# Unrolled VectorE layer loop, a separate opening order for the first feed-forward phase, narrower bank waits before the first Strassen-type units, and HGRN2 scores spread over the next projection

A Trainium2 kernel in raw Bass, reviewed for correctness before it was run.

## The reference

~~~python
import jax, jax.numpy as jnp
from jax import lax
import numpy as np
D_MODEL = 1024
BATCH = 1
SEQ = 512
DEPTH = 2
CHUNK = 64
D_FF = 2816
SSD_WIDTH = D_MODEL // 2
SSD_HEAD_DIM = 64
SSD_HEADS = SSD_WIDTH // SSD_HEAD_DIM
SSD_GROUPS = 2
SSD_STATE = 64
SSD_CONV = 4
SSD_CONV_DIM = SSD_WIDTH + 2 * SSD_GROUPS * SSD_STATE
HG_WIDTH = D_MODEL - SSD_WIDTH
HG_HEADS = 8
HG_VAL_HEAD = HG_WIDTH // HG_HEADS
HG_KEY_HEAD = 64
HG_KEY_DIM = HG_HEADS * HG_KEY_HEAD
HG_CHUNK = 16
D_MIX = SSD_WIDTH + HG_WIDTH
D_PROJ = SSD_WIDTH + SSD_CONV_DIM + SSD_HEADS + 2 * HG_KEY_DIM + 2 * HG_WIDTH
NORM_EPS = 1e-6
kernel_name = "hymba_ssd_hgrn2_macaron_trunk"
def rmsnorm(x, w):
    xf = x.astype(jnp.float32)
    xf = xf * lax.rsqrt(jnp.mean(xf * xf, axis=-1, keepdims=True) + NORM_EPS)
    return (xf * w.astype(jnp.float32)).astype(x.dtype)
def swiglu(h, w_gate, w_up, w_down):
    return (jax.nn.silu(h @ w_gate) * (h @ w_up)) @ w_down
def chunk_state_scan(decay, contrib):
    decay_t = jnp.moveaxis(decay, 1, 0)
    contrib_t = jnp.moveaxis(contrib, 1, 0)
    def step(state, inp):
        d, c = inp
        return d * state + c, state
    _, prev = lax.scan(step, jnp.zeros_like(contrib_t[0]), (decay_t, contrib_t))
    return jnp.moveaxis(prev, 0, 1)
def causal_depthwise_conv(u, w, b):
    L = u.shape[1]
    upad = jnp.pad(u, ((0, 0), (SSD_CONV - 1, 0), (0, 0)))
    out = sum(upad[:, k:k + L] * w[k] for k in range(SSD_CONV))
    return out + b
def ssd_mixer(z, xbc_raw, dt_raw, conv_w, conv_b, dt_bias, a_log, d_skip, norm_w):
    Bsz, L, _ = z.shape
    nc = L // CHUNK
    R = SSD_HEADS // SSD_GROUPS
    xbc = jax.nn.silu(causal_depthwise_conv(xbc_raw, conv_w, conv_b))
    xs, Bm, Cm = jnp.split(xbc, [SSD_WIDTH, SSD_WIDTH + SSD_GROUPS * SSD_STATE], axis=-1)
    dt = jax.nn.softplus(dt_raw + dt_bias)
    A = -jnp.exp(a_log).reshape(SSD_GROUPS, R)
    xs = xs.reshape(Bsz, nc, CHUNK, SSD_GROUPS, R, SSD_HEAD_DIM)
    Bm = Bm.reshape(Bsz, nc, CHUNK, SSD_GROUPS, SSD_STATE)
    Cm = Cm.reshape(Bsz, nc, CHUNK, SSD_GROUPS, SSD_STATE)
    dt = dt.reshape(Bsz, nc, CHUNK, SSD_GROUPS, R)
    x_dt = xs * dt[..., None]
    a_cum = jnp.cumsum(dt * A, axis=2)
    causal = jnp.tril(jnp.ones((CHUNK, CHUNK), dtype=bool))[None, None, :, :, None, None]
    seg = a_cum[:, :, :, None] - a_cum[:, :, None, :]
    decay_ts = jnp.where(causal, jnp.exp(jnp.where(causal, seg, 0.0)), 0.0)
    cb = jnp.einsum('bctgn,bcsgn->bctsg', Cm, Bm)
    y_intra = jnp.einsum('bctsg,bctsgr,bcsgrp->bctgrp', cb, decay_ts, x_dt)
    decay_end = jnp.exp(a_cum[:, :, -1:] - a_cum)
    contrib = jnp.einsum('bcsgn,bcsgr,bcsgrp->bcgrpn', Bm, decay_end, x_dt)
    chunk_decay = jnp.exp(a_cum[:, :, -1])[..., None, None]
    s_prev = chunk_state_scan(chunk_decay, contrib)
    y_inter = jnp.einsum('bctgn,bcgrpn,bctgr->bctgrp', Cm, s_prev, jnp.exp(a_cum))
    y = y_intra + y_inter + d_skip.reshape(SSD_GROUPS, R)[:, :, None] * xs
    y = y.reshape(Bsz, L, SSD_WIDTH) * jax.nn.silu(z)
    yg = y.reshape(Bsz, L, SSD_GROUPS, SSD_WIDTH // SSD_GROUPS)
    yg = yg * lax.rsqrt(jnp.mean(yg * yg, axis=-1, keepdims=True) + NORM_EPS)
    return yg.reshape(Bsz, L, SSD_WIDTH) * norm_w
def hgrn2_mixer(q_raw, f_raw, i_raw, g_raw, lb, norm_w):
    Bsz, L, _ = q_raw.shape
    nc = L // HG_CHUNK
    kshp = (Bsz, nc, HG_CHUNK, HG_HEADS, HG_KEY_HEAD)
    lbh = lb.reshape(HG_HEADS, HG_KEY_HEAD)
    a = f_raw.reshape(kshp)
    q = jax.nn.silu(q_raw).reshape(kshp)
    f = lbh + (1.0 - lbh) * jax.nn.sigmoid(a)
    logf = jnp.log(f)
    k = (1.0 - lbh) * jax.nn.sigmoid(-a)
    v = i_raw.reshape(Bsz, nc, HG_CHUNK, HG_HEADS, HG_VAL_HEAD)
    b = jnp.cumsum(logf, axis=2)
    b_last = b[:, :, -1:]
    b_ref = b[:, :, HG_CHUNK // 2 - 1:HG_CHUNK // 2]
    qe_rel = q * jnp.exp(b - b_ref)
    ke_rel = k * jnp.exp(b_ref - b)
    kd = k * jnp.exp(b_last - b)
    mask = jnp.tril(jnp.ones((HG_CHUNK, HG_CHUNK), dtype=bool))
    scores = jnp.einsum('bcthd,bcshd->bchts', qe_rel, ke_rel)
    scores = jnp.where(mask, scores, 0.0)
    o_intra = jnp.einsum('bchts,bcshv->bcthv', scores, v)
    contrib = jnp.einsum('bcshd,bcshv->bchdv', kd, v)
    decay = jnp.exp(b_last[:, :, 0])[..., None]
    s_prev = chunk_state_scan(decay, contrib)
    o_inter = jnp.einsum('bcthd,bchdv->bcthv', q * jnp.exp(b), s_prev)
    o = (o_intra + o_inter).reshape(Bsz, L, HG_HEADS, HG_VAL_HEAD)
    o = o * lax.rsqrt(jnp.mean(o * o, axis=-1, keepdims=True) + NORM_EPS) * norm_w
    o = o * jax.nn.silu(g_raw.reshape(Bsz, L, HG_HEADS, HG_VAL_HEAD))
    return o.reshape(Bsz, L, HG_WIDTH)
def setup_inputs(seed: int = 0) -> dict:
    key = jax.random.key(seed)
    ks = jax.random.split(key, 24)
    f32 = jnp.float32
    def nrm(k, shape, fan_in):
        return jax.random.normal(k, shape, f32) * (fan_in ** -0.5)
    def gain(k, shape):
        return 1.0 + 0.05 * jax.random.normal(k, shape, f32)
    u = jax.random.uniform(ks[11], (DEPTH, SSD_HEADS), f32)
    dt0 = jnp.exp(u * (jnp.log(0.1) - jnp.log(0.001)) + jnp.log(0.001))
    dt_bias = dt0 + jnp.log(-jnp.expm1(-dt0))
    return {
        "x": jax.random.normal(ks[0], (BATCH, SEQ, D_MODEL), f32),
        "ffn1_norm": gain(ks[1], (DEPTH, D_MODEL)),
        "ffn1_w_gate": nrm(ks[2], (DEPTH, D_MODEL, D_FF), D_MODEL),
        "ffn1_w_up": nrm(ks[3], (DEPTH, D_MODEL, D_FF), D_MODEL),
        "ffn1_w_down": nrm(ks[4], (DEPTH, D_FF, D_MODEL), D_FF),
        "mix_norm": gain(ks[5], (DEPTH, D_MODEL)),
        "w_in": nrm(ks[6], (DEPTH, D_MODEL, D_PROJ), D_MODEL),
        "ssd_conv_w": nrm(ks[7], (DEPTH, SSD_CONV, SSD_CONV_DIM), SSD_CONV),
        "ssd_conv_b": 0.02 * jax.random.normal(ks[8], (DEPTH, SSD_CONV_DIM), f32),
        "ssd_dt_bias": dt_bias,
        "ssd_a_log": jnp.log(jax.random.uniform(ks[9], (DEPTH, SSD_HEADS), f32, 1.0, 16.0)),
        "ssd_d": gain(ks[10], (DEPTH, SSD_HEADS)),
        "ssd_norm_w": gain(ks[12], (DEPTH, SSD_WIDTH)),
        "hg_lb_logits": 0.5 * jax.random.normal(ks[13], (DEPTH, HG_KEY_DIM), f32),
        "hg_norm_w": gain(ks[14], (DEPTH, HG_VAL_HEAD)),
        "w_out": nrm(ks[15], (DEPTH, D_MIX, D_MODEL), D_MIX),
        "ffn2_norm": gain(ks[16], (DEPTH, D_MODEL)),
        "ffn2_w_gate": nrm(ks[17], (DEPTH, D_MODEL, D_FF), D_MODEL),
        "ffn2_w_up": nrm(ks[18], (DEPTH, D_MODEL, D_FF), D_MODEL),
        "ffn2_w_down": nrm(ks[19], (DEPTH, D_FF, D_MODEL), D_FF),
        "final_norm": gain(ks[20], (D_MODEL,)),
    }
def reference(x, ffn1_norm, ffn1_w_gate, ffn1_w_up, ffn1_w_down, mix_norm, w_in,
              ssd_conv_w, ssd_conv_b, ssd_dt_bias, ssd_a_log, ssd_d, ssd_norm_w,
              hg_lb_logits, hg_norm_w, w_out, ffn2_norm, ffn2_w_gate, ffn2_w_up,
              ffn2_w_down, final_norm):
    f32 = jnp.float32
    lb_p = jax.nn.softmax(hg_lb_logits.astype(f32), axis=0)
    lower_bounds = jnp.cumsum(lb_p, axis=0) - lb_p[0]
    split_idx = list(np.cumsum([SSD_WIDTH, SSD_CONV_DIM, SSD_HEADS,
                                HG_KEY_DIM, HG_KEY_DIM, HG_WIDTH])[:])
    for l in range(DEPTH):
        x = x + 0.5 * swiglu(rmsnorm(x, ffn1_norm[l]), ffn1_w_gate[l], ffn1_w_up[l], ffn1_w_down[l])
        h = rmsnorm(x, mix_norm[l])
        proj = (h @ w_in[l]).astype(f32)
        z, xbc, dt_raw, q_raw, f_raw, i_raw, g_raw = jnp.split(proj, split_idx, axis=-1)
        y_ssd = ssd_mixer(z, xbc, dt_raw, ssd_conv_w[l].astype(f32), ssd_conv_b[l].astype(f32),
                          ssd_dt_bias[l].astype(f32), ssd_a_log[l].astype(f32),
                          ssd_d[l].astype(f32), ssd_norm_w[l].astype(f32))
        y_hg = hgrn2_mixer(q_raw, f_raw, i_raw, g_raw, lower_bounds[l], hg_norm_w[l].astype(f32))
        y = jnp.concatenate([y_ssd, y_hg], axis=-1).astype(x.dtype)
        x = x + y @ w_out[l]
        x = x + 0.5 * swiglu(rmsnorm(x, ffn2_norm[l]), ffn2_w_gate[l], ffn2_w_up[l], ffn2_w_down[l])
    return rmsnorm(x, final_norm)
_drawn_inputs = setup_inputs
def setup_inputs(seed=0):
    import zlib
    import numpy as np
    out = dict(_drawn_inputs(seed))
    spreads = {}
    factors = {'ssd_conv_b': 2.851}
    for name, (base, spread) in spreads.items():
        noise = np.random.default_rng([zlib.crc32(name.encode()), seed]).standard_normal(out[name].shape)
        drawn = base * np.exp(spread * noise) if base else spread * noise
        out[name] = __import__('jax').numpy.asarray(drawn.astype(out[name].dtype))
    for name, factor in factors.items():
        out[name] = (out[name] * factor).astype(out[name].dtype)
    return out
~~~

## The kernel before

This version passed the check below.

Parts that the change does not touch are left out, as marked.

~~~python
import numpy as np
import concourse.bass as bass
from concourse import mybir
from concourse.alu_op_type import AluOpType as ALU
from contextlib import ExitStack
F32 = mybir.dt.float32
F32R = mybir.dt.float32r
I32 = mybir.dt.int32
ACT = mybir.ActivationFunctionType
AX = mybir.AxisListType
P = 128
DEPTH = 2
T = 512
TC = T // P
D = 1024
KD = D // P
FF = 2816
NJ = FF // P
SSD_W = 512
GN = 128
NP = 4
HALF = 64
CH = 16
CT = P // CH
CREF = CH // 2 - 1
EPS = 1e-6
BIG = 8e37
MAGIC = float(0x5F3759DF - 2 ** 22 - 2 ** 30)
NS = 4
BW = KD * P
UP_BLOCKS = 2 * NJ
PLAIN = 4
UNITS = NJ - PLAIN
PARTS = [(0, 12), (12, NJ)]
PIECES = [[(0, 6), (6, 12)], [(12, 17), (17, 22)]]
HT = T // 2
KH = KD // 2
HW = KH * P
T1, T2, T4, B11, T3, B21, B22 = range(7)
TERMS = 7
B12 = 3
TERM_BANKS = (5, 7)
MOVES = (B11, T1, T2, B22, B21, T3, T4)
# ... lines 44 to 48 left out
FFN_BLOCKS = UP_BLOCKS + 2 * 2 * KD
FFN_ORDER = {}
# ... lines 51 to 58 left out
PROJ = ([("f", 0), ("f", 1), ("f", 2), ("f", 3), ("q", 0)]
# ... lines 60 to 62 left out
NPROJ = len(PROJ)
AT = {kp: n for n, kp in enumerate(PROJ)}
TURNS = [None, AT["B", 0], AT["C", 0], AT["g", 0]]
SCORES = [AT["q", 1], AT["q", 2], AT["q", 3], AT["xs", 0]]
OUTS = [AT["B", 0], AT["C", 0], AT["g", 0], AT["z", 0]]
VALUES_AFTER = 4
VALUES = 4
PBLOCKS = []
# ... lines 71 to 78 left out
MIX_ROWS = NPROJ + VALUES
# ... lines 80 to 82 left out
W = FFN2 + FFN_BLOCKS
assert W % NS == 0 and MIX0 % NS == 0 and FFN2 % NS == 0
LAST_BLOCK = {n: MIX0 + i for i, (n, _, _) in enumerate(PBLOCKS)}
VALUES0 = MIX0 + PBLOCKS.index((-1, 0, 2))
assert VALUES0 + VALUES - 1 == LAST_BLOCK[-1]
WN = 0
CW = WN + 3 * KD
CB = CW + 6 * 4
SN = CB + 6
DC = SN + NP
HN = DC + NP
DTB = HN + 1
NEGA = DTB + 8
NIN = NEGA + 8
LB = NIN
OLB = LB + NP
NCOL = OLB + NP
CONV_B, CONV_C = 4, 5
LW = BW // 2
OUT_PIECES = [(half, c) for half in range(2) for c in range(TC)]
OUT_BANKS = (0, 1, 2, 3, 4, 5, 7, 6)
OUT_FRONT, OUT_BACK = (1, 2, 5, 7), (3, 4, 6, 8)
TANHS = ([("q", 0), ("q", 1), ("cv", "B"), ("q", 2), ("cv", "C"), ("q", 3), ("g", 0)]
         + [x for p in range(NP) for x in (("cv", p), ("z", p))] + [("g", 1), ("g", 2), ("g", 3)])
DVE_STEPS = 246
CONVS = ["B", "C", 0, 1, 2, 3]
# ... lines 109 to 121 left out
def trunk_kernel(nc, x_cols, cols, first_norm, logits, lead, up1, dn1, mix, dt_in, up2, dn2, out):
    ctx = ExitStack()
    with ctx:
        def sb(name, shape, dt=F32, at=ctx):
            return at.enter_context(nc.sbuf_tensor(name, shape, dt))
        def ev(name, per=0, before=0, credit=0):
            return Event(ctx.enter_context(nc.semaphore(name)), per, before, credit)
# ... lines 129 to 143 left out
        ROW = 4 * T
# ... lines 145 to 149 left out
        REGION = S0 + 62 * 1024
# ... lines 151 to 156 left out
        HERE, THERE = (56, 0), (0, 56)
# ... lines 158 to 163 left out
        TEMP = [(HERE[c] + 48, HERE[c] + 52, 112, 116) for c in range(2)]
# ... lines 165 to 258 left out
        ps = ctx.enter_context(nc.psum_tensor("ps", [P, 8, T], F32))
# ... lines 260 to 277 left out
        DOWN, NORM = 4, 6
        MIXED = (4, 5, 1, 2, 4, 5, 7, 6)
# ... lines 280 to 330 left out
        dve_step = ctx.enter_context(nc.semaphore("dve_step"))
# ... lines 332 to 463 left out
        def _(pool):
# ... lines 465 to 498 left out
            def ffn(l, c, wb):
                def index(u):
                    return UNITS * c + u - PLAIN
                def terms_low(k):
                    pool.wait_ge(terms_high.sem, terms_high.upto(l, KH * c + k))
                    pool.tensor_tensor(tlo[c][:, k, 0:B11 * HT],
# ... lines 505 to 569 left out
        def _(act):
# ... lines 571 to 602 left out
            with act.Fori(0, DEPTH) as l:
# ... lines 604 to 611 left out
                def ffn(c, wb, k0, gain0):
# ... lines 613 to 621 left out
                    def plain_silu(j):
                        act.wait_ge(g_out.sem, g_out.upto(l, PLAIN * c + j))
                        act.activation(plain_g[c][:, j, :], plain_g[c][:, j, :], ACT.Silu)\
                            .then_inc(plain_silu_g.sem, 1)
# ... lines 626 to 842 left out
                def chunk_decays():
                    def ends(j0, j1, step=1):
                        return b[:].rearrange("p a (c j i) -> p (a c) j i", j=CT, i=CH)[:, :, j0:j1:step, CH - 1]
                    ready(f_sum, NP - 1)
                    act.activation(dq[:, :, 1:CT], ends(0, CT - 1), ACT.Exp)
# ... lines 848 to 856 left out
                for n, (kind, pr) in enumerate(PROJ):
# ... lines 858 to 879 left out
                    if n == VALUES_AFTER:
# ... lines 881 to 895 left out
                        hg_exps(1)
                    if kind == "q" and pr:
                        plain_tanh("q", pr)
                    if kind in ("B", "C"):
# ... lines 900 to 912 left out
                    if n == AT["g", 0]:
                        hg_out(2)
                        keys_copy(3)
                        for g in range(2):
                            ready(cb, g)
                            do(cb_copied, cbm[:, g].rearrange("p c t -> p (c t)"), bank(5 + g), ACT.Copy)
                        ready(score, 5)
                        for g in range(2):
                            for h in range(2):
# ... lines 922 to 939 left out
                    if n == AT["xs", 2]:
                        hg_hi(0)
                    if kind == "g" and pr:
                        plain_tanh("g", pr)
                        if pr == 2:
# ... lines 945 to 953 left out
                ffn(1, FFN2, 2 * KD, WN + 2 * KD)
            act.wait_ge(norm_sum.sem, norm_sum.upto(DEPTH, 0))
            act.activation(rt[:], bank(NORM)[:, 0:TC], ACT.Ln, scale=1.0 / D, bias=first[:, 0:1])\
               .then_inc(last_log.sem, 1)
            act.wait_ge(last_log.sem, 1)
            act.activation(rt[:], rt[:], ACT.Exp, scale=-0.5).then_inc(last_exp.sem, 1)
            act.wait_ge(norm_rms.sem, norm_rms.upto(DEPTH, 0))
            for c in range(TC):
                act.wait_ge(out_turned.sem, OUT_FRONT[c])
# ... lines 963 to 965 left out
        def _(dve):
# ... lines 967 to 1016 left out
            dve.memset(r[:, 0:T // 2], 1.0).then_inc(r_set.sem, 1)
            for e, n in ((g_out, 2), (u_out, 2), (proj_out, 3), (x_tile, 2), (tanh_used, 2)):
                for _ in range(n):
                    dve.sem_inc(e.sem, 1)
# ... lines 1021 to 1027 left out
            def first_sum(m):
                dve.wait_ge(x_sq.sem, m + 1)
                if m == 1:
                    tt(acc[:], sq8[:, 0, :], sq8[:, 1, :], ALU.add).then_inc(x_sum.sem, 1)
                elif m:
                    dve.wait_ge(x_sum.sem, m)
                    tt(acc[:], acc[:], sq8[:, m, :], ALU.add).then_inc(x_sum.sem, 1)
            dve.sem_inc(x_sum.sem, 1)
            for m in range(KD):
                low_part(0, m - KD, first[:, m:m + 1], 0)
                lead_low(m)
                if m == KD - 2:
                    dve.wait_ge(loaded.sem, 32)
                    did(tt(lt[:, 0, :], lg[:, 0, :], lg[:, 1, :], ALU.max))
                    settle()
                    tt(lg[:], lg[:], lt[:, 0:1, :].to_broadcast([P, DEPTH, NP]), ALU.subtract)\
                        .then_inc(lg_max.sem, 1)
                if m >= NS:
                    first_sum(2 * (m - NS))
                    first_sum(2 * (m - NS) + 1)
            did(dve.tensor_copy(gain1[:], first[:]))
            ahead = own.n
            with dve.Fori(0, DEPTH) as l:
                own.base, own.n = l * DVE_STEPS + ahead, 0
                dve.wait_ge(dve_step, own.base)
                dve.wait_ge(x_low.sem, x_low.upto(l, -1))
                dve.wait_ge(lg_exp.sem, 2)
                dve.tensor_copy(par[:, 0:NIN], par_all[:, l, 0:NIN]).then_inc(par_set.sem, 1)
                dve.wait_ge(par_set.sem, par_set.upto(l, 0))
                def ready(e, k=0):
                    dve.wait_ge(e.sem, e.upto(l, k))
                def made(e, ins):
                    ins.then_inc(e.sem, 1)
                def alone():
                    settle()
                    did(dve.memset(spare[:], 0.0))
                def col(c):
                    return par[:, c:c + 1]
                def gate_bounds():
                    did(ts(par[:, CW:SN], par[:, CW:SN], 0.5, None, ALU.mult))
                    did(ts(par[:, NEGA:NEGA + 8], par[:, NEGA:NEGA + 8], -1.0, None, ALU.mult))
                    did(tt(lt[:, 0, :], lg[:, 0, :], lg[:, 1, :], ALU.add))
                    settle()
                    did(dve.reciprocal(lt[:, 1, :], lt[:, 0, :]))
                    settle()
                    did(tt(lp[:], lg[:], lt[:, 1:2, :].to_broadcast([P, DEPTH, NP]), ALU.mult))
                    settle()
                    did(tt(lt[:, 2, :], lp[:, 0, :], lp[:, 1, :], ALU.add))
# ... lines 1076 to 1081 left out
                def ffn(c, wb, k0, gain0):
                    def index(u):
                        return UNITS * c + u - PLAIN
                    def gain(m):
                        return gain1[:, m:m + 1] if c == 0 else col(WN + KD + m)
                    def make_terms(k):
                        t, first_bank, second_bank = terms[c][k], bank(TERM_BANKS[0]), bank(TERM_BANKS[1])
                        b11, t3 = first_bank[:, 0:HT], first_bank[:, HT:T]
# ... lines 1090 to 1101 left out
                        made(terms_made, tt(t[:, T4, :], b21, t[:, T2, :], ALU.subtract))
                    def terms_low(k):
                        ready(mixed_high, KH * c + k)
                        made(terms_low_dve, tt(tlo[c][:, k, B11 * HT:].rearrange("p (b t) -> p b t", t=T), term_banks(),
                                               thi[c][:, k, B11 * HT:].bitcast(F32).rearrange("p (b t) -> p b t", t=T),
                                               ALU.subtract))
                    def plain_gate(j):
                        ready(blk, wb + 2 * j)
                        made(g_out, tt(plain_g[c][:, j, :], bank(j % 2), r[:], ALU.mult))
                    def plain_up(j):
                        ready(blk, wb + 2 * j + 1)
                        made(u_out, tt(plain_u[c][:, j, :], bank(2 + j % 2), r[:], ALU.mult))
                    def plain_hidden(j):
                        ready(u_out, PLAIN * c + j)
                        ready(plain_silu_g, PLAIN * c + j)
                        ready(terms_low_pool, KH * c + j)
# ... lines 1118 to 1129 left out
                    def make_sum(u, n):
                        b, v = wb + up_block(u), index(u)
                        dst = bank(sum_bank(u, n))
                        if n == 2 or u > PLAIN:
                            ready(slot_low_dve, 3 * v + n - 2)
                        if u == PARTS[1][0] + 1 and n == 0:
                            ready(x_part, KD * c + KD - 1)
                        if n == 0:
                            loaded_block(b + 1)
                            ins = tt(dst, quarter(b + 1, 0), quarter(b + 1, 1), ALU.add)
                        elif n == 1:
                            loaded_block(b)
                            ready(sum_made, 3 * v)
# ... lines 1143 to 1159 left out
                        made(unit_out, tt(upper(u)[0][:, HT:T], bank(unit_banks(u)[1])[:, 0:HT], acc[:, 0:HT], ALU.add))
                    def gate_first(u):
                        ready(unit_done, 5 * index(u) + A12)
                        ready(unit_copied, 3 * index(u))
                        made(unit_out, tt(upper(u)[0][:, 0:HT], bank(unit_banks(u)[2])[:, 0:HT], sq[:, 0:HT], ALU.add))
                    def up_second(u):
                        ready(blk, wb + up_block(u))
                        ready(unit_copied, 3 * index(u) + 1)
                        made(unit_out, tt(upper(u)[1][:, HT:T], bank(unit_banks(u)[0])[:, 0:HT], sq[:, HT:T], ALU.add))
                    def hidden_second(u):
                        gate, up = upper(u)
                        ready(silu_g, index(u))
                        ready(unit_out, 3 * index(u) + 2)
                        did(tt(up[:, HT:T], gate[:, HT:T], up[:, HT:T], ALU.mult))
                    def hidden_first(u):
                        gate, up = upper(u)
                        ready(blk, wb + up_block(u) + 1)
                        made(hid, tt(up[:, 0:HT], bank(unit_banks(u)[0])[:, 0:HT], gate[:, 0:HT], ALU.mult))
                    norm(l, 2 * c)
                    norm_copy(l, 2 * c)
                    alone()
                    make_terms(0)
                    plain_gate(0)
                    terms_low(0)
                    make_terms(1)
                    plain_up(0)
                    terms_low(1)
                    make_terms(2)
                    plain_gate(1)
                    plain_up(1)
                    terms_low(2)
                    make_terms(3)
                    plain_gate(2)
                    make_sum(PLAIN, 0)
                    terms_low(3)
                    plain_up(2)
                    make_sum(PLAIN, 1)
                    slot_low(PLAIN, 0)
                    make_sum(PLAIN, 2)
                    slot_low(PLAIN, 1)
                    slot_low(PLAIN, 2)
                    plain_gate(3)
                    plain_up(3)
                    for part, (j0, j1) in enumerate(PARTS):
                        u0 = max(j0, PLAIN)
                        for u in range(u0, j1):
                            more = u + 1 < j1
                            if more:
                                make_sum(u + 1, 0)
                            if u > u0:
                                hidden_first(u - 1)
                            if more:
                                make_sum(u + 1, 1)
# ... lines 1213 to 1256 left out
                    for m in range(KD):
                        def down(m):
                            ready(blk, wb + down_block(1, m, 1))
                            ready(x_part, KD * c + m)
                            return stt(x[:, m, :], bank(DOWN + m % 2), 0.5, x[:, m, :], ALU.mult, ALU.add)
                        residual(l, k0 + m, col(gain0 + m), down, c == 1 and m == KD - 1)
                ffn(0, 0, 0, WN)
                did(dve.memset(wg[:].rearrange("p k m -> p (k m)"), 0.0))
# ... lines 1265 to 1270 left out
                def evac(n):
# ... lines 1272 to 1274 left out
                    if kind == "f":
                        made(proj_out, tt(g2[:, p % 2, :], src, r[:], ALU.mult))
                    elif kind in ("B", "C", "xs"):
                        made(proj_out, tt(xr[:, 3:T + 3], src, r[:], ALU.mult))
                    else:
# ... lines 1280 to 1344 left out
                def by_chunks(ap):
                    return ap.rearrange("p (c i) -> p c i", i=CH)
                def hg_dist_first(p):
                    if p >= 2:
                        ready(score, 2 * p - 3)
                    ready(f_sum, p)
                    bb = by_chunks(b[:, p, :])
                    made(dist, tt(by_chunks(e1[p % 2][:]), bb,
                                  bb[:, :, CREF:CREF + 1].to_broadcast([P, T // CH, CH]), ALU.subtract))
                def hg_dist_end(p):
                    bb = by_chunks(b[:, p, :])
                    made(dist, tt(by_chunks(e4[p % 2][:]),
                                  bb[:, :, CH - 1:CH].to_broadcast([P, T // CH, CH]), bb, ALU.subtract))
                def hg_k(p):
                    ready(hexp, 4 * p)
                    made(key_mul, stt(e2[p % 2][:], km[:, p, :], col(OLB + p), e2[p % 2][:], ALU.mult, ALU.mult))
                    ready(hexp, 4 * p + 3)
                    made(key_mul, stt(e4[p % 2][:], km[:, p, :], col(OLB + p), e4[p % 2][:], ALU.mult, ALU.mult))
                def q_silu(p):
                    ready(proj_out, AT["q", p])
                    silu(("q", p), g2[:, 0, :], g2[:, 1, :])
                def hg_q(p):
                    ready(tanh_used, TANHS.index(("q", p)))
                    ready(hexp, 4 * p + 1)
                    made(query_mul, tt(e1[p % 2][:], g2[:, 1, :], e1[p % 2][:], ALU.mult))
                    ready(hexp, 4 * p + 2)
                    made(query_mul, tt(e3[p % 2][:], g2[:, 1, :], e3[p % 2][:], ALU.mult))
                def hg_tables():
                    ready(decay)
# ... lines 1374 to 1383 left out
                def by_chunk(ap, j=CT):
                    return ap.rearrange("p (c j i) -> p c j i", j=j, i=CH)
                def times(p, dst, src, table, cs, js, j=CT):
                    f = table[:, TC * p:TC * p + TC, :]
                    if j != CT:
                        f = f.rearrange("p c (g j) -> p (c g) j", j=j)
                    f = f[:, cs, js] if table is not f1[0] and table is not f1[1] else f[:, cs, :]
                    made(level, tt(by_chunk(dst, j)[:, cs, js, :], by_chunk(src, j)[:, cs, js, :],
                                   f.unsqueeze(3).to_broadcast([*f.shape, CH]), ALU.mult))
                def key_levels(p):
                    ready(key_mul, 2 * p + 1)
                    if p:
                        ready(turned, p - 1)
                    times(p, ks[:], e4[p % 2][:], to_k, slice(0, TC - 1), slice(0, CT))
                    times(p, w1[p % 2][:], e4[p % 2][:], f1[0], slice(0, TC), slice(0, CT // 2))
                    times(p, w2[p % 2][:], e4[p % 2][:], f2, slice(0, 2 * TC), slice(0, 2), 4)
# ... lines 1400 to 1639 left out
                assert own.n == DVE_STEPS, own.n
            own.base, own.n = ahead + DEPTH * DVE_STEPS, 0
            dve.wait_ge(last_log.sem, 1)
            minus_half, tmp = (bank(NORM)[:, i * TC:i * TC + TC] for i in (1, 2))
# ... lines 1644 to 1650 left out
            stt(rt[:], tmp, 1.5, rt[:], ALU.add, ALU.mult).then_inc(norm_rms.sem, 1)
            dve.wait_ge(norm_rms.sem, norm_rms.upto(DEPTH, 0))
            for c in range(TC):
                dve.wait_ge(out_turned.sem, OUT_BACK[c])
# ... lines 1655 to 1657 left out
        def _(pe):
# ... lines 1659 to 1689 left out
            for l in range(DEPTH):
                def ready(e, k=0):
                    pe.wait_ge(e.sem, e.upto(l, k))
                def norm_steps(ph, n, k):
                    if n == 0 and k in (0, KD - 1):
                        ready(x_low, KD * ph - KD + (KD - 2 if k == 0 else KD - 1))
                    if (n, k) == (0, 5):
# ... lines 1697 to 1699 left out
                def ffn(c, wb):
# ... lines 1701 to 1703 left out
                    def begin(b):
                        j, kind = b // 2, b % 2
                        free = (g_out, u_out)[kind]
                        ready(free, PLAIN * c + j - 2)
                        ready(split, wb + b)
                    def begin_lead(q):
                        jj, kind = q // 2, q % 2
                        free = (g_out, u_out)[kind]
                        ready(free, PLAIN * c + jj - 2)
                        pe.wait_ge(lead_split.sem, q + 1)
# ... lines 1714 to 1717 left out
                    def up_staggered():
                        taken = 0
                        for step in range(KD + NS - 1):
                            for q in range(NS):
                                k = step - q
                                if k == 0:
                                    if c == 0:
                                        begin_lead(q)
                                    else:
                                        begin(q)
                                        if q in (1, 2):
                                            ready(x_tile, KD + MIXED.index(3 - q))
                                if c == 0 and k == KD // 2:
                                    ready(split, wb + q)
                                if q == 0 and k < KD:
                                    ready(x_low, KD * ph - KD + k)
                                if 0 <= k < KD:
# ... lines 1735 to 1745 left out
                            last = tile_products(b % NS, k)
                        last.then_inc(blk.sem, 1)
                    def half_product(u, i, dst, start):
                        cols = slice(MOVES[i] * HT, MOVES[i] * HT + HT)
                        wh, wl = slot(whi, i), slot(wlo, i)
                        for k in range(KH):
                            s = slice(k * P, k * P + P)
                            mm(bank(dst)[:, 0:HT], wh[:, s], thi[c][:, k, cols], start=start and k == 0, stop=False,
                               skip_group_check=True)
                            mm(bank(dst)[:, 0:HT], wh[:, s], tlo[c][:, k, cols], start=False, stop=False,
                               skip_group_check=True)
                            last = mm(bank(dst)[:, 0:HT], wl[:, s], thi[c][:, k, cols], start=False, stop=k == KH - 1,
                                      skip_group_check=True)
                        last.then_inc((unit_done if i < S3 else blk).sem, 1)
                    def unit(u, before):
                        q, z, y = unit_banks(u)
                        v, b = index(u), wb + up_block(u)
                        ready(slot_low_pool, 2 * v)
                        if u == PLAIN:
                            ready(terms_low_dve, KH * c + KH - 1)
                            ready(terms_low_pool, KH * c + KH - 1)
                        if u < PLAIN + 2:
                            ready(g_out, PLAIN * c + PLAIN - 1)
                            ready(u_out, PLAIN * c + PLAIN - 1)
                        else:
                            ready(hid, index(u - 2))
                        half_product(u, A11, q, True)
                        if before is not None:
                            unit_end(before)
                        ready(slot_low_dve, 3 * v)
                        if u >= PLAIN + 2:
                            ready(unit_out, 3 * (v - 2))
                        half_product(u, S1, z, True)
                        ready(slot_low_dve, 3 * v + 1)
                        ready(unit_copied, 3 * v)
                        half_product(u, S2, q, False)
                        ready(slot_low_dve, 3 * v + 2)
                        ready(unit_copied, 3 * v + 1)
                        half_product(u, S4, z, False)
                        ready(slot_low_pool, 2 * v + 1)
                        if u >= PLAIN + 2:
                            ready(unit_out, 3 * (v - 2) + 1)
                        half_product(u, A12, y, True)
                        ready(split, b)
                        ready(unit_copied, 3 * v + 2)
                        half_product(u, S3, q, False)
                    def unit_end(u):
                        ready(split, wb + up_block(u) + 1)
                        ready(unit_out, 3 * index(u) + 2)
                        half_product(u, A22, unit_banks(u)[0], False)
                    def down(part, m, before):
                        j0, j1 = PARTS[part]
                        if part == 0 and m >= 2:
                            ready(x_part, KD * c + m - 2)
                        if part == 1:
                            if m < 2:
                                ready(x_part, KD * c + KD - 2 + m)
                            else:
                                ready(x_tile, KD * ph + m - 2)
                        for i, (k0, k1) in enumerate(PIECES[part]):
                            w = wb + down_block(part, m, i)
                            ready(split, w)
                            for j in range(k0, k1):
                                if m == 0 and j < PLAIN:
                                    ready(plain_low, PLAIN * c + j)
                                elif m == 0:
                                    ready(hid_low, index(j))
                                last = products(bank(DOWN + m % 2), w % NS, j - k0,
                                                (hid_hi_tile(c, j), hid_lo_tile(c, j)), j == j0, j == j1 - 1)
                                if j == j0 + 1 and before is not None:
                                    unit_end(before)
                            last.then_inc(blk.sem, 1)
# ... lines 1818 to 1875 left out
                            last = mm(bank(5 + g)[:, cols_of(c)], bf[gg, cols_of(c)], cf[gg, cols_of(c)],
                                      start=True, stop=True)
                            if c == TC - 1:
                                last.then_inc(cb.sem, 1)
                def hg_turn(p):
                    ready(level, 6 * p)
                    if p:
                        ready(state, p - 1)
                    else:
                        ready(acb_split)
                    for c in range(TC - 1):
                        last = pe.transpose(bank(3)[:, cols_of(c)], ks[:, cols_of(c)], ident[:])
                    last.then_inc(turned.sem, 1)
                def hg_scores_ready(p):
                    ready(level, 6 * p + 4)
                    if p == 0:
                        ready(v_tok, TC - 1)
                    elif p < 3:
                        ready(score_masked, 2 * p - 1)
                    else:
                        ready(cb_copied, 1)
                def hg_scores(p):
                    def scores(c, h, s0, t0, n, keys, queries):
                        c0 = c * P
                        hh = slice(HALF * h, HALF * h + HALF)
                        return mm(bank(5 + h)[s0:s0 + n, c0 + t0:c0 + t0 + n],
                                  keys[p % 2][hh, c0 + s0:c0 + s0 + n], queries[p % 2][hh, c0 + t0:c0 + t0 + n],
                                  start=True, stop=True)
                    for c in range(TC):
                        for s0 in range(0, P, 2 * CH):
                            for h in range(2):
                                scores(c, h, s0, s0, 2 * CH, e2, e1)
                    for c in range(TC):
                        for s0 in range(0, P, 2 * CH):
                            for h in range(2):
                                scores(c, h, s0, s0 + CH, CH, e4, e3)
                    for c in range(TC):
                        for s0 in range(0, P, 4 * CH):
                            for h in range(2):
                                scores(c, h, s0, s0 + 2 * CH, 2 * CH, w2, w2)
                    for c in range(TC):
                        for h in range(2):
                            last = scores(c, h, 0, 4 * CH, 4 * CH, w1, w1)
                            if c == TC - 1:
                                last.then_inc(score.sem, 1)
                def value(p, c, h):
                    return vt[:, c, P * p + HALF * h:P * p + HALF * h + HALF]
                def hg_contribs(p):
                    ready(kd_tok, p)
                    for c in range(TC - 1):
                        for h in range(2):
                            hh = slice(HALF * h, HALF * h + HALF)
                            last = mm(bank(3)[hh, HALF * c:HALF * c + HALF], kdt[:, c, hh], value(p, c, h),
                                      start=True, stop=True)
                    last.then_inc(contrib.sem, 1)
                def hg_outs(p):
                    hg_outs_inside(p)
                    hg_outs_before(p)
                def hg_outs_inside(p):
                    ready(score_masked, 2 * p + 1)
                    if p:
                        ready(o_out, 2 * p - 1)
                    for c in range(TC):
                        for h in range(2):
                            hh = slice(HALF * h, HALF * h + HALF)
                            mm(bank(7)[hh, cols_of(c)], value(p, c, h), sm[:, p % 2, h, cols_of(c)],
# ... lines 1942 to 1952 left out
                def ssd_turn(p):
                    ready(tanh_used, TANHS.index(("cv", p)))
                    ready(dt_tok)
                    if p == 0:
# ... lines 1957 to 1959 left out
                        ready(to_end)
                    elif p in (2, 3):
                        ready(head_used, p - 2)
                    if p:
# ... lines 1964 to 1987 left out
                def ssd_outs(p):
                    ready(s_state, p)
                    ready(lm_made, 2 * p + 1)
                    if p == 0:
                        ready(head_split)
                    elif p < 3:
                        ready(y_gated, p - 1)
                    else:
# ... lines 1996 to 2045 left out
                for i, (n, k0, k1) in enumerate(PBLOCKS):
# ... lines 2047 to 2051 left out
                            chunk_ends()
                        if k0 == 4:
                            sums_turn()
                        if k1 == KD:
                            hg_turn(0)
                        continue
                    if k0 == 0:
                        ready(proj_out, n - 3)
                    for k in range(k0, k1):
                        norm_steps(1, n, k)
                        if k == KD - 1 and n in SCORES:
                            hg_scores_ready(SCORES.index(n))
                        if k == KD - 1 and n in OUTS:
                            hg_outs_before_ready(OUTS.index(n))
                        if k == KD - 1 and n == AT["g", 0]:
                            ready(b_tok)
                        if k == 3 and n == AT["xs", 1]:
                            head_select()
                        if k == 5 and n == AT["z", 1]:
                            head_turn()
                        last = products(bank(n % 3), w % NS, k - k0, h_tile(k), k == 0, k == KD - 1)
                    last.then_inc(blk.sem, 1)
                    if k1 < KD:
                        continue
                    if n in SCORES:
                        hg_scores(SCORES.index(n))
                        hg_contribs(SCORES.index(n))
                    if n in OUTS:
                        hg_outs(OUTS.index(n))
                    if n in TURNS:
                        hg_turn(TURNS.index(n))
                    if n == AT["C", 0]:
                        b_turn()
                    if n == AT["g", 0]:
                        cb_products()
                    if n == AT["f", 0]:
                        dt_products()
                    if n == AT["f", 1]:
                        dt_select()
                    if n == AT["f", 3]:
                        dt_cumulate()
                    if n == 18:
                        group_sums(0)
                    if n in (14, 16, 18, 20):
                        ssd_outs((n - 14) // 2)
                    if n in (12, 14, 16, 18):
                        ssd_turn((n - 12) // 2)
                    if n in (13, 15, 17, 19):
# ... lines 2100 to 2110 left out
                SOON, LATE = (0, 1, 4, 5, 6), (7, 2, 3)
# ... lines 2112 to 2149 left out
            FRONT, BACK = range(KD // 2), range(KD // 2, KD)
            pe.wait_ge(diag.sem, diag.upto(DEPTH - 1, 0))
            pe.wait_ge(x_tile.sem, x_tile.upto(DEPTH - 1, 3 * KD - 2))
            for c in range(2):
                turn(c, FRONT).then_inc(out_turned.sem, 1)
            turn(TC, BACK[:-1])
            norm_products(DEPTH, 0)
            turn(TC, BACK[-1:]).then_inc(out_turned.sem, 1)
            turn(TC + 1, BACK).then_inc(out_turned.sem, 1)
            turn(2, FRONT).then_inc(out_turned.sem, 1)
            turn(TC + 2, BACK).then_inc(out_turned.sem, 1)
            turn(3, FRONT).then_inc(out_turned.sem, 1)
            pe.wait_ge(norm_rms.sem, norm_rms.upto(DEPTH, 0))
            turn(TC + 3, BACK).then_inc(out_turned.sem, 1)
def kernel(**inputs):
    import concourse.bacc as bacc
    from concourse.bass_utils import run_bass_kernel_spmd
    a = {k: np.asarray(v) for k, v in inputs.items()}
# ... lines 2168 to 2175 left out
    def up(gate, up_):
        t = np.stack([col_tiles(gate), col_tiles(up_)], axis=2)
        return np.ascontiguousarray(t.reshape(DEPTH, UP_BLOCKS, P, BW))
    def rows8(v):
        return np.broadcast_to(v[:, None, :], (DEPTH, P, 8))
    following = np.concatenate([a["ffn1_norm"][1:], a["final_norm"][None]])
    cols = np.concatenate([
        tile_cols(a["mix_norm"]), tile_cols(a["ffn2_norm"]), tile_cols(following),
        a["ssd_conv_w"].reshape(DEPTH, 4, 6, P).transpose(0, 3, 2, 1).reshape(DEPTH, P, 24),
        tile_cols(a["ssd_conv_b"]), tile_cols(a["ssd_norm_w"]),
        tile_cols(np.repeat(a["ssd_d"], HALF, axis=1)),
        np.tile(a["hg_norm_w"], (1, 2))[:, :, None],
# ... lines 2188 to 2191 left out
    for name, width in (("z", 512), ("xs", 512), ("B", 128), ("C", 128), ("dt", 8), ("q", 512), ("f", 512),
                        ("i", 512), ("g", 512)):
        starts[name], at = at, at + width
    blocks = [k_major(w_in, starts[kind] + P * p, P).reshape(DEPTH, P, BW) for kind, p in PROJ]
    values = k_major(w_in, starts["i"], 4 * P)
    blocks[VALUES_AFTER + 1:VALUES_AFTER + 1] = [values[:, :, 2 * i:2 * i + 2].reshape(DEPTH, P, BW) for i in range(VALUES)]
    up1 = up(a["ffn1_w_gate"], a["ffn1_w_up"])
    mix = np.concatenate([np.stack(blocks, axis=1), col_tiles(a["w_out"])], axis=1)
# ... lines 2200 to 2208 left out
    aps = [nc.dram_tensor(f"in_{k}", v.shape, mybir.dt.from_np(v.dtype), kind="ExternalInput").ap()
           for k, v in arrays.items()]
    out = nc.dram_tensor("out_0", a["x"].shape, F32, kind="ExternalOutput").ap()
# ... lines 2212 to 2215 left out
~~~

## The change

The change removes stalls on TensorE. The VectorE layer loop becomes a Python loop, so the first feed-forward phase of the first layer can evacuate its first gate and up banks earlier relative to making the Strassen-type terms. TensorE starts unit `PLAIN` when the one bank it needs next is free, instead of waiting for all four plain evacuations. The HGRN2 intra-chunk scores are issued one 128-token block at a time, three of them between the products of the following projection, with the contributions right behind them.

~~~diff
--- before.py
+++ after.py
@@ -1046,9 +1046,9 @@
                     first_sum(2 * (m - NS))
                     first_sum(2 * (m - NS) + 1)
             did(dve.tensor_copy(gain1[:], first[:]))
             ahead = own.n
-            with dve.Fori(0, DEPTH) as l:
+            for l in range(DEPTH):
                 own.base, own.n = l * DVE_STEPS + ahead, 0
                 dve.wait_ge(dve_step, own.base)
                 dve.wait_ge(x_low.sem, x_low.upto(l, -1))
                 dve.wait_ge(lg_exp.sem, 2)
@@ -1177,19 +1177,32 @@
                         made(hid, tt(up[:, 0:HT], bank(unit_banks(u)[0])[:, 0:HT], gate[:, 0:HT], ALU.mult))
                     norm(l, 2 * c)
                     norm_copy(l, 2 * c)
                     alone()
-                    make_terms(0)
-                    plain_gate(0)
-                    terms_low(0)
-                    make_terms(1)
-                    plain_up(0)
-                    terms_low(1)
-                    make_terms(2)
-                    plain_gate(1)
-                    plain_up(1)
-                    terms_low(2)
-                    make_terms(3)
+                    if (l, c) == (0, 0):
+                        plain_gate(0)
+                        make_terms(0)
+                        plain_up(0)
+                        terms_low(0)
+                        make_terms(1)
+                        plain_gate(1)
+                        terms_low(1)
+                        plain_up(1)
+                        make_terms(2)
+                        terms_low(2)
+                        make_terms(3)
+                    else:
+                        make_terms(0)
+                        plain_gate(0)
+                        terms_low(0)
+                        make_terms(1)
+                        plain_up(0)
+                        terms_low(1)
+                        make_terms(2)
+                        plain_gate(1)
+                        plain_up(1)
+                        terms_low(2)
+                        make_terms(3)
                     plain_gate(2)
                     make_sum(PLAIN, 0)
                     terms_low(3)
                     plain_up(2)
@@ -1763,18 +1776,21 @@
                         ready(slot_low_pool, 2 * v)
                         if u == PLAIN:
                             ready(terms_low_dve, KH * c + KH - 1)
                             ready(terms_low_pool, KH * c + KH - 1)
-                        if u < PLAIN + 2:
-                            ready(g_out, PLAIN * c + PLAIN - 1)
+                        if u == PLAIN:
+                            ready(g_out, PLAIN * c + PLAIN - 2)
+                        elif u == PLAIN + 1:
                             ready(u_out, PLAIN * c + PLAIN - 1)
                         else:
                             ready(hid, index(u - 2))
                         half_product(u, A11, q, True)
                         if before is not None:
                             unit_end(before)
                         ready(slot_low_dve, 3 * v)
-                        if u >= PLAIN + 2:
+                        if u == PLAIN:
+                            ready(g_out, PLAIN * c + PLAIN - 1)
+                        elif u >= PLAIN + 2:
                             ready(unit_out, 3 * (v - 2))
                         half_product(u, S1, z, True)
                         ready(slot_low_dve, 3 * v + 1)
                         ready(unit_copied, 3 * v)
@@ -1782,9 +1798,11 @@
                         ready(slot_low_dve, 3 * v + 2)
                         ready(unit_copied, 3 * v + 1)
                         half_product(u, S4, z, False)
                         ready(slot_low_pool, 2 * v + 1)
-                        if u >= PLAIN + 2:
+                        if u == PLAIN:
+                            ready(u_out, PLAIN * c + PLAIN - 2)
+                        elif u >= PLAIN + 2:
                             ready(unit_out, 3 * (v - 2) + 1)
                         half_product(u, A12, y, True)
                         ready(split, b)
                         ready(unit_copied, 3 * v + 2)
@@ -1893,32 +1911,28 @@
                     elif p < 3:
                         ready(score_masked, 2 * p - 1)
                     else:
                         ready(cb_copied, 1)
-                def hg_scores(p):
+                def hg_scores(p, c):
                     def scores(c, h, s0, t0, n, keys, queries):
                         c0 = c * P
                         hh = slice(HALF * h, HALF * h + HALF)
                         return mm(bank(5 + h)[s0:s0 + n, c0 + t0:c0 + t0 + n],
                                   keys[p % 2][hh, c0 + s0:c0 + s0 + n], queries[p % 2][hh, c0 + t0:c0 + t0 + n],
                                   start=True, stop=True)
-                    for c in range(TC):
-                        for s0 in range(0, P, 2 * CH):
-                            for h in range(2):
-                                scores(c, h, s0, s0, 2 * CH, e2, e1)
-                    for c in range(TC):
-                        for s0 in range(0, P, 2 * CH):
-                            for h in range(2):
-                                scores(c, h, s0, s0 + CH, CH, e4, e3)
-                    for c in range(TC):
-                        for s0 in range(0, P, 4 * CH):
-                            for h in range(2):
-                                scores(c, h, s0, s0 + 2 * CH, 2 * CH, w2, w2)
-                    for c in range(TC):
+                    for s0 in range(0, P, 2 * CH):
                         for h in range(2):
-                            last = scores(c, h, 0, 4 * CH, 4 * CH, w1, w1)
-                            if c == TC - 1:
-                                last.then_inc(score.sem, 1)
+                            scores(c, h, s0, s0, 2 * CH, e2, e1)
+                    for s0 in range(0, P, 2 * CH):
+                        for h in range(2):
+                            scores(c, h, s0, s0 + CH, CH, e4, e3)
+                    for s0 in range(0, P, 4 * CH):
+                        for h in range(2):
+                            scores(c, h, s0, s0 + 2 * CH, 2 * CH, w2, w2)
+                    for h in range(2):
+                        last = scores(c, h, 0, 4 * CH, 4 * CH, w1, w1)
+                    if c == TC - 1:
+                        last.then_inc(score.sem, 1)
                 def value(p, c, h):
                     return vt[:, c, P * p + HALF * h:P * p + HALF * h + HALF]
                 def hg_contribs(p):
                     ready(kd_tok, p)
@@ -2069,14 +2083,17 @@
                             head_select()
                         if k == 5 and n == AT["z", 1]:
                             head_turn()
                         last = products(bank(n % 3), w % NS, k - k0, h_tile(k), k == 0, k == KD - 1)
+                        if n - 1 in SCORES and k < TC - 1:
+                            hg_scores(SCORES.index(n - 1), k + 1)
+                            if k == TC - 2:
+                                hg_contribs(SCORES.index(n - 1))
                     last.then_inc(blk.sem, 1)
                     if k1 < KD:
                         continue
                     if n in SCORES:
-                        hg_scores(SCORES.index(n))
-                        hg_contribs(SCORES.index(n))
+                        hg_scores(SCORES.index(n), 0)
                     if n in OUTS:
                         hg_outs(OUTS.index(n))
                     if n in TURNS:
                         hg_turn(TURNS.index(n))
~~~

## The check

The check is the build for the chip, then a run in the instruction-level simulator with its race detector on. The run must end, and the outputs must be finite and agree with the reference within bounds. The ways it can end:

A. it passes
B. a data race: two accesses to the same memory (SBUF, PSUM or DRAM) that nothing orders, a PSUM bank conflict among them
C. a semaphore race: a wait that different increments can meet, or an increment or clear that is not ordered with a wait and can change what the wait sees
D. deadlock or hang: instructions wait on each other for ever, whether the build finds the cycle, the simulator stops, or the run times out
E. NaN or inf turns up in an output or on the way
F. wrong values: finite, but they differ from the reference by more than the check allows
G. a read of memory that was never written or still holds another tile's data, or an access out of bounds
H. the build refuses the kernel: no space, an operand or instruction that the hardware rules do not allow, or a check of the builder such as low-precision accumulation
I. the chip stops the program with an error

## The review, before the run

**VectorE unroll.** `own.base` becomes the integer `l * DVE_STEPS + ahead`. The reordered calls are the same set, so `assert own.n == DVE_STEPS` should hold. TensorE already calls `upto` with integer layers on the same kind of events. `par_all[:, l, 0:NIN]` takes an integer. Residual risk: trace-time Python state in unshown lines would now be consumed twice.

**First phase order.**
- `plain_gate(0)` and `plain_up(0)` need blocks 0 and 1. Those begin on the `g_out` and `u_out` credits of 2, `lead_split`, `split` and `x_low`. None of these visibly needs `make_terms`.
- `make_terms(k+1)` still follows `terms_low(k)`, which waits for `mixed_high`. Banks 5 and 7 are therefore not overwritten before ScalarE and VectorE have read them.
- Gates only move earlier relative to terms, so a ScalarE order that satisfied the old sequence should still complete. The exception would be ScalarE holding back the splits of blocks 0 to 3 until after term 0. Those four slots fill ahead of the phase.
- `plain_gate(0)` now reads `r` straight after `alone()`, whose `settle()` covers the counted norm writes.

**Unit waits.** Plain gates use banks 0 and 1, plain ups banks 2 and 3.
- For `u == PLAIN`, A11 waits `g_out` 2, the last use of bank 0. S1 waits `g_out` 3, which frees bank 1. A12 waits `u_out` 2, which frees bank 2.
- VectorE runs `plain_up(2)` before `plain_gate(3)`, so `g_out` 3 also implies bank 2 is free. Swapping z and y would do no harm.
- `u == PLAIN + 1` waits `u_out` 3 for bank 3, and `g_out` 3 was already passed.
- `terms_low_dve` and `terms_low_pool` are still awaited at `PLAIN`, which covers banks 5 and 7.
- `unit_banks` is not shown; q = 0 fits the waits. The sums and slot lows VectorE still has to do do not visibly touch `acc` or `sq`, which the earlier unit copies may fill.

**Score interleave.** The orders in `TANHS` and in the n tests give `SCORES` = 5, 7, 9, 11 and `OUTS` = 6, 8, 10, 12. So `n - 1 in SCORES` selects exactly the `OUTS` projections.
- Block 0 follows projection n. Blocks 1, 2, 3 follow k = 0, 1, 2 of n + 1, then contributions. Each block is issued once.
- Within a 128-column block the overwriting order e2/e1, e4/e3, w2, w1 is kept. Blocks have disjoint columns.
- Projections accumulate in bank n % 3; scores use banks 5 and 6, contributions bank 3. The PSUM page of the Trainium skill confines a starting matmul's clear to its own bank, so the open projection group survives. `head_turn` and the staggered blocks already interleave this way.
- `score` still gets one increment per h at c = 3, two per p, after every earlier matmul of that bank. `hg_dist_first(p)` waits `2 * p - 3`, so e and w tiles are not replaced early.
- `hg_scores_ready(p)` precedes block 0 and nothing else uses banks 5 and 6 until the scores are masked. `cb_products` still follows `hg_outs(2)`.
- Contributions still precede `hg_outs_before_ready`, `hg_outs` and `hg_turn(p+1)`. `kd_tok` guards bank 3.
- `last` is local in the helpers, so `blk` is incremented by the final product.

**Deadlock.** `score` now depends on `proj_out(n - 2)` and the split of block n + 1. For n + 1 = 8, 10, 12 that evacuation is q1, q2, q3, which `level` already required. For 6 it is index 3, earlier than q0. With `NS = 4`, weight splitting should run ahead of the score waits. `ready(score, 5)` on ScalarE follows `ready(cb, g)`, which is later still on TensorE.

**Numerics.** Products and values are unchanged.

**Least trusted place.** The score increment moving behind the next block's split, because the ScalarE and Pool split orders are not shown. Next is `unit_banks`.

A 0.72, B 0.08, C 0.02, D 0.09, E 0.01, F 0.03, G 0.01, H 0.03, I 0.01

Forecast: A.

## The result

The version deadlocked.

~~~text
DeadlockException: Deadlock detected!
simulate(): machine quiescent with 10 timeline(s) still parked — deadlock:
  core 0 I-14155: parked on SemWait { wait: SyncWait { sync_type: semaphore, id: 206, ant_name: Some("state"), wait_mode: sem_ge_imm, wait_value: Some(1), wait_reg: None }, receive_overhead_ns: 12 }
  core 0 I-1966: parked on SemWait { wait: SyncWait { sync_type: semaphore, id: 123, ant_name: Some("high"), wait_mode: sem_ge_reg, wait_value: None, wait_reg: Some("Pool_tmp_1963") }, receive_overhead_ns: 35 }
  core 0 I-1967: parked on DeviceAcquire { device: Engine { engine: Pool, component: WAIT_STAGE }, role: OTHER, parts: DeviceParts { mask: 65535, mode: 0 } }
  core 0 I-1968: parked on DeviceAcquire { device: Engine { engine: Pool, component: WAIT_STAGE }, role: OTHER, parts: DeviceParts { mask: 65535, mode: 0 } }
  core 0 I-1969: parked on DeviceAcquire { device: Engine { engine: Pool, component: WAIT_STAGE }, role: OTHER, parts: DeviceParts { mask: 65535, mode: 0 } }
  core 0 I-1970: parked on DeviceAcquire { device: Engine { engine: Pool, component: WAIT_STAGE }, role: OTHER, parts: DeviceParts { mask: 65535, mode: 0 } }
  core 0 I-24907: parked on SemWait { wait: SyncWait { sync_type: semaphore, id: 124, ant_name: Some("split"), wait_mode: sem_ge_reg, wait_value: None, wait_reg: Some("SP_tmp_910") }, receive_overhead_ns: 0 }
  core 0 I-4647: parked on SemWait { wait: SyncWait { sync_type: semaphore, id: 125, ant_name: Some("blk"), wait_mode: sem_ge_reg, wait_value: None, wait_reg: Some("Activation_tmp_4644") }, receive_overhead_ns: 8 }
  core 0 I-4649: parked on DeviceAcquire { device: Engine { engine: Activation, component: WAIT_STAGE }, role: OTHER, parts: DeviceParts { mask: 65535, mode: 0 } }
  core 0 I-7589: parked on SemWait { wait: SyncWait { sync_type: semaphore, id: 198, ant_name: Some("score"), wait_mode: sem_ge_imm, wait_value: Some(2), wait_reg: None }, receive_overhead_ns: 11 }
  Core 0: DVE waits for PE, PE waits for DVE.
  The program has branches, so an instruction said to be still to come may never run.
  Core 0: DVE is stuck at I-7589 (EventSemaphore, just before kernel.py:1063): score (Sem198) is 1 and must be >= 2. PE I-14305 (Matmult, kernel.py:1919) would add 1, but comes 145 instructions after I-14155, where PE is stuck; 6 more instructions would add to it.
  Core 0: PE is stuck at I-14155 (EventSemaphore, just before kernel.py:1680): state (Sem206) is 0 and must be >= 1. DVE I-7597 (TensorScalarPtr, kernel.py:1435) would add 1, but comes 5 instructions after I-7589, where DVE is stuck; 7 more instructions would add to it.
[cut]
~~~

## The repair

A later version passed the same check. Against the failing version:

~~~diff
--- before.py
+++ after.py
@@ -1924,20 +1924,20 @@
                             scores(c, h, s0, s0, 2 * CH, e2, e1)
                     for s0 in range(0, P, 2 * CH):
                         for h in range(2):
                             scores(c, h, s0, s0 + CH, CH, e4, e3)
                     for s0 in range(0, P, 4 * CH):
                         for h in range(2):
                             scores(c, h, s0, s0 + 2 * CH, 2 * CH, w2, w2)
                     for h in range(2):
                         last = scores(c, h, 0, 4 * CH, 4 * CH, w1, w1)
-                    if c == TC - 1:
-                        last.then_inc(score.sem, 1)
+                        if c == TC - 1:
+                            last.then_inc(score.sem, 1)
                 def value(p, c, h):
                     return vt[:, c, P * p + HALF * h:P * p + HALF * h + HALF]
                 def hg_contribs(p):
                     ready(kd_tok, p)
                     for c in range(TC - 1):
                         for h in range(2):
                             hh = slice(HALF * h, HALF * h + HALF)
                             last = mm(bank(3)[hh, HALF * c:HALF * c + HALF], kdt[:, c, hh], value(p, c, h),
                                       start=True, stop=True)
~~~

## Why

The fault is in the rewritten `hg_scores(p, c)`. The old function signalled inside the loop over `h`:

`for h in range(2):` / `last = scores(c, h, 0, 4 * CH, 4 * CH, w1, w1)` / `if c == TC - 1:` / `last.then_inc(score.sem, 1)`

When the outer loop over `c` was removed, the `if` came out one level too far. In the failing version it stands at the indentation of `for h in range(2):`, so it runs once after the loop. `last` is then the matmul for `h = 1` only. Each pair `p` raises `score` once instead of twice.

The waits still count two per pair. `hg_dist_first` uses `ready(score, 2 * p - 3)`, and ScalarE uses `ready(score, 5)`, the sixth increment, before the fourth pair's scores are needed.

The tool's numbers confirm the count. `score` is 1, I-14305 would add 1, and "6 more instructions would add to it". That makes 8 increments in the program: four pairs, two layers, one each. The old code gave 16.

The cycle, in code order:
- On VectorE the wait I-7589 for `score` at 2 stands before I-7597, which raises `state` to 1. I-7597 and the "7 more" make eight increments. One per pair and layer fits that, so I-7597 would be the first pair's in layer 0.
- On TensorE the first pair's single `score` increment has fired. Next comes I-14155, the wait for `state` at 1. The next `score` increment, I-14305, comes 145 instructions after that. By the loop order it belongs to the second pair.

VectorE therefore waits for I-14305, which sits behind TensorE's wait. TensorE waits for I-7597, which sits behind VectorE's wait. With two increments per pair, both of the first pair's increments would stand ahead of I-14155 in TensorE's order.

ScalarE is parked on `blk`, which TensorE raises. That fits a stall behind this cycle. SP on `split` and Pool on `high` probably follow too, but their producers are not shown.

The repair moves exactly two lines, the `if` and the `then_inc`, back inside the loop over `h`. It is a cure and does not merely silence the check. The first increment again marks the last matmul of bank 5 and the second that of bank 6, and the total is again two per pair. The later version passed with nothing else changed. The unrolled VectorE loop, the first-phase order, the new unit waits and the interleaved score blocks therefore do not cause the hang by themselves.

Two things are not settled. Neither message names the calling line; "just before" seems to give the line of the instruction after the wait. By the printed line marks, 1063 is the memset in VectorE's `alone`, and 1680 lies in left-out TensorE lines ahead of its `ready`. The VectorE wait may be a mask of the first pair's second head, in lines left out; `hg_dist_first(2)` would also ask for 2, but it goes on to a `tt`, not to `alone`. The TensorE wait probably lies in the body of `hg_outs_before_ready`, which is left out and is called just before `products`; `ready(state, p - 1)` in `hg_turn(1)` would ask for the same value, but it comes after `hg_outs(0)` and is followed by `pe.transpose`, at a much later line.

## On a chip

Yes, a chip would hang too. By the code the missing increments never come, so TensorE and VectorE each wait on a semaphore that the other raises later. The Trainium skill's page on debugging hangs lists an unsatisfiable set of semaphore waits as a cause of kernel hangs; no chip run is shown.

## The review in hindsight

The step that went wrong is "`score` still gets one increment per h at c = 3, two per p, after every earlier matmul of that bank." This is the old behaviour carried over to the new text. The `if` was taken to be still inside `for h in range(2):`, but in the added lines both stand in the same column, while in the removed lines the `if` is one level deeper.

Running the new body for c = 3 shows it before any run: two final matmuls, then one `then_inc`, so four per layer. The review quoted `ready(score, 5)` itself. That wait needs six increments from three pairs, and the new code gives three.

The deadlock section then examined only the order of the waits and took the count as given. The score increment was named as the least trusted place, but for coming behind the next block's split, which the repair left as it was. D got 0.09.

## What to carry to other kernels

When a loop is removed and its body dedented, check each `then_inc` against the loop it belonged to: a moved `if` may run once after an inner loop instead of once per trip. Recount the increments from the new text and set the total against the highest index any waiter uses. In a deadlock report, where the producer is fully unrolled, each increment adds 1 and nothing clears the semaphore, the current value plus the increments still to come gives the program's total, and a total that is half the expected one points to lost increments.
